# A change to a kernel

A Trainium2 kernel in raw Bass for eight cores. Each change is traced through the code before it is run; then its result is given, and at the end why.

## The inputs

From the reference program:

~~~python
D_MODEL = 1024
BATCH = 4
SEQ = 8192
DEPTH = 1
D_CONV = D_MODEL
CONV_WIDTH = 3
D_POOL = D_MODEL
POOL_WINDOWS = (2, 4, 8, 16)
N_POOL_GROUPS = len(POOL_WINDOWS)
POOL_GROUP = D_POOL // N_POOL_GROUPS
IN_COLS = 3 * D_CONV + D_POOL + 2 * D_MODEL
IN_SPLITS = (D_CONV, 2 * D_CONV, 3 * D_CONV, 3 * D_CONV + D_POOL, 3 * D_CONV + D_POOL + D_MODEL)
N_GROUPS = 8
EXPERTS_PER_GROUP = 8
N_EXPERTS = N_GROUPS * EXPERTS_PER_GROUP
TOP_K = 2
D_EXPERT = 512
MOE_BLOCK = 128
LN_EPS = 1e-5
DEEPNORM_ALPHA = (2.0 * DEPTH) ** 0.25
DEEPNORM_BETA = (8.0 * DEPTH) ** -0.25
N_MOD = 6
def setup_inputs(seed: int = 0) -> dict:
    key = jax.random.key(seed)
    ks = jax.random.split(key, 24)
    L = DEPTH
    beta = DEEPNORM_BETA
    def nrm(k, shape, s):
        return jax.random.normal(k, shape, jnp.float32) * s
    col_scale = jnp.concatenate([
        jnp.full((D_CONV,), beta, jnp.float32), jnp.ones((2 * D_CONV,), jnp.float32),
        jnp.full((D_POOL,), beta, jnp.float32), jnp.ones((2 * D_MODEL,), jnp.float32)])
    return {
        "x": nrm(ks[0], (BATCH, SEQ, D_MODEL), 1.0),
        "c": nrm(ks[1], (BATCH, D_MODEL), 1.0),
        "w_ada": nrm(ks[2], (L, D_MODEL, N_MOD * D_MODEL), 0.1 * D_MODEL ** -0.5),
        "b_ada": nrm(ks[3], (L, N_MOD * D_MODEL), 0.01),
        "w_in": nrm(ks[4], (L, D_MODEL, IN_COLS), D_MODEL ** -0.5) * col_scale,
        "conv_w": nrm(ks[5], (L, CONV_WIDTH, D_CONV), CONV_WIDTH ** -0.5),
        "w_out_conv": nrm(ks[6], (L, D_CONV, D_MODEL), beta * D_CONV ** -0.5),
        "w_pool": nrm(ks[7], (L, N_POOL_GROUPS, POOL_GROUP, POOL_GROUP), beta * POOL_GROUP ** -0.5),
        "pool_scale": 1.0 + nrm(ks[8], (L, D_POOL), 0.1),
        "w_o": nrm(ks[9], (L, D_MODEL, D_MODEL), beta * D_MODEL ** -0.5),
        "ln1_g": 1.0 + nrm(ks[10], (L, D_MODEL), 0.05),
        "ln1_b": nrm(ks[11], (L, D_MODEL), 0.02),
        "w_group": nrm(ks[12], (L, D_MODEL, N_GROUPS), D_MODEL ** -0.5),
        "b_group": nrm(ks[13], (L, N_GROUPS), 0.01),
        "w_router": nrm(ks[14], (L, D_MODEL, N_EXPERTS), D_MODEL ** -0.5),
        "b_router": nrm(ks[15], (L, N_GROUPS, EXPERTS_PER_GROUP), 0.01),
        "w_gate": nrm(ks[16], (L, N_EXPERTS, D_MODEL, D_EXPERT), D_MODEL ** -0.5),
        "w_up": nrm(ks[17], (L, N_EXPERTS, D_MODEL, D_EXPERT), beta * D_MODEL ** -0.5),
        "w_down": nrm(ks[18], (L, N_EXPERTS, D_EXPERT, D_MODEL), beta * D_EXPERT ** -0.5),
        "ln2_g": 1.0 + nrm(ks[19], (L, D_MODEL), 0.05),
        "ln2_b": nrm(ks[20], (L, D_MODEL), 0.02),
    }
~~~

## The kernel

This version passes the check below. Parts that the changes do not touch are left out, as marked.

~~~python
import contextlib
import dataclasses
import numpy as np
import concourse.bass as bass
import concourse.mybir as mybir
from concourse.bass_utils import run_bass_kernel_spmd
F32 = mybir.dt.float32
BF16 = mybir.dt.bfloat16
I32 = mybir.dt.int32
AF = mybir.ActivationFunctionType
ALU = mybir.AluOpType
AX = mybir.AxisListType
NCORES = 8
D = 1024
KD = 8
SEQ = 8192
TOK = 4096
HL = 16
T = 256
NT = TOK // T
NSUB = TOK // 128
NEXP = 64
DEXP = 512
CAP = 256
NBLK = NEXP * CAP // 128
# ... lines 26 to 29 left out
NPRE = 32
# ... lines 31 to 39 left out
def psum_order():
    ring = []
    def mixer(key):
        ring.append((key, mixer.n % 7))
        mixer.n += 1
    mixer.n = 0
    def conv(i, c0):
        mixer(("pv", i, c0))
        mixer(("pc", i, c0))
        mixer(("pb", i, c0))
    def wo(j):
        mixer(("wo", j, 0))
        mixer(("wo", j, 1))
    def route(j):
# ... lines 54 to 60 stand in the diff
            mixer(("hc", 0))
        conv(i, 0)
        if i == 1:
            for hh in range(2):
                mixer(("g1", hh))
            mixer(("rb",))
        if i > 0:
            wo(j0)
        conv(i, 2)
        if i > 0:
            wo(j1)
        if i == 0:
            mixer(("hc", 1))
        conv(i, 4)
        if i > 0:
            route(j0)
        conv(i, 6)
        if i == 0:
            mixer(("hp", 0))
            mixer(("hp", 1))
        mixer(("pp", i, 0))
        mixer(("pp", i, 2))
        if i > 0:
            route(j1)
        mixer(("pp", i, 4))
        mixer(("pp", i, 6))
# ... lines 87 to 98 stand in the diff
    for e in range(-1, NEXP):
        if e + 1 < NEXP:
            for b in range(2):
                for hh in range(2):
                    moe(("xb", (e + 1) * 2 + b, hh))
        if e >= 0:
            for f in range(4):
                moe(("gu", e, f))
            for b in range(2):
                for hh in range(2):
                    moe(("dn", e * 2 + b, hh))
        if e == 4:
            moe(("ad5",))
# ... lines 112 to 119 stand in the diff
        return nc.dram_tensor(name, list(shape), dt, kind="ExternalInput").ap()
    xs = din("xs", [TOK, D])
    xT = din("xT", [NT, 128, KD * T])
    xTh = din("xTh", [128, KD * HL])
    cvec = din("cvec", [128, KD])
    hm = din("hm", [128, 1])
    icnt = din("icnt", [128, 4 * T])
    w_ada = din("w_ada", [24, 128, KD * 256])
# ... lines 128 to 142 left out
    w_gate = din("w_gate", [NEXP, 128, KD * DEXP])
    w_up = din("w_up", [NEXP, 128, KD * DEXP])
    w_down = din("w_down", [NEXP, 128, 4 * D])
    out = nc.dram_tensor("out", [TOK, D], F32, kind="ExternalOutput").ap()
    n_dram = nc.dram_tensor("n_dram", [TOK, D], F32, kind="Internal").ap()
    rows_dram = nc.dram_tensor("rows_dram", [NEXP * CAP, D], F32, kind="Internal").ap()
    tokbuf = nc.dram_tensor("tokbuf", [NEXP * CAP, 1], F32, kind="Internal").ap()
    wgb = nc.dram_tensor("wgb", [NPRE, 128, KD * DEXP], BF16, kind="Internal").ap()
    wub = nc.dram_tensor("wub", [NPRE, 128, KD * DEXP], BF16, kind="Internal").ap()
    wdb = nc.dram_tensor("wdb", [NPRE, 128, 4 * D], BF16, kind="Internal").ap()
    AW = 53150
    with contextlib.ExitStack() as es:
        arena = es.enter_context(nc.sbuf_tensor("arena", [128, AW], F32))
        psb = [es.enter_context(nc.psum_tensor("ps%d" % b, [128, 512], F32))[:, :] for b in range(8)]
        def sem(name):
# ... lines 158 to 164 stand in the diff
            n = min(b, 7)
            count[n] += 1
            use[key] = Use(place[b], mm[n], ev[n], count[n])
        st = {"off": 0}
        def alloc(n, dt=F32):
            words = (n + 1) // 2 if dt == BF16 else n
            words = (words + 1) // 2 * 2
            a = arena[:, st["off"]:st["off"] + words]
            st["off"] += words
            assert st["off"] <= AW, st["off"]
            if dt != F32:
                a = a.bitcast(dt)
            return a[:, 0:n]
        def alloc_pair(n):
# ... lines 179 to 185 stand in the diff
        tokidi = alloc(NSUB, I32)
        tokidf = alloc(NSUB)
        epst = alloc(1)
        cvt = alloc(KD)
        cst = alloc(KD, BF16)
        modT = alloc(48)
        badT = alloc(48)
# ... lines 193 to 203 left out
        brt = alloc(72)
        uTh = alloc(KD * HL, BF16).rearrange("p (k n) -> p k n", k=KD)
        iota8 = alloc(8)
        mhalf = alloc(1)
        mone = alloc(1)
        iota8i = alloc(8, I32)
        S1f = alloc(NSUB)
# ... lines 211 to 217 stand in the diff
        wov = alloc(KD * D, BF16).rearrange("p (k n) -> p k n", k=KD)
        wa = [w.rearrange("p k n -> p (k n)").rearrange("p (q k n) -> p q k n", q=4, k=KD) for w in (wocv, wov)]
        wplv = alloc(4 * 2 * 256, BF16).rearrange("p (g k n) -> p g k n", g=4, k=2)
        wrtv = alloc(KD * 72).rearrange("p (k n) -> p k n", k=KD)
        bc_g1 = alloc(D)
        nTv = alloc(D).rearrange("p (k n) -> p k n", k=KD)
        wp = [t.bitcast(BF16).rearrange("p (k n) -> p k n", k=KD) for t in (nTv.rearrange("p k n -> p (k n)"), bc_g1)]
# ... lines 225 to 248 left out
        sg = [alloc(512), alloc(512)]
        wtmp = arena[:, st["off"] - 1024:st["off"] - 1024 + KD * 72].rearrange("p (k n) -> p k n", k=KD)
        m1b = [alloc(T), alloc(T)]
        m2b = alloc(T)
        lg = alloc(72)
        mx8 = alloc(8)
        gi8 = alloc(8, mybir.dt.uint32)
# ... lines 256 to 262 stand in the diff
        el = alloc(8)
        em8 = alloc(8)
        ei8 = alloc(8, mybir.dt.uint32)
        eif = alloc(2)
# ... lines 267 to 275 stand in the diff
        zer = t1p.rearrange("p c n -> p (c n)")[:, 0:128]
        print("SBUF words of the mixer:", st["off"], "of", AW)
        st["off"] = persist_end
        wexp = []
        for sl in range(3):
            a = alloc(KD * DEXP, BF16)
            b = alloc(KD * DEXP, BF16)
            c = alloc(4 * D, BF16)
            wexp.append((a.rearrange("p (k n) -> p k n", k=KD), b.rearrange("p (k n) -> p k n", k=KD),
                         c.rearrange("p (k n) -> p k n", k=4)))
        xg = [alloc(D) for _ in range(4)]
        xbT = [alloc(KD * CAP, BF16).rearrange("p (k n) -> p k n", k=KD) for _ in range(2)]
        sgt = [alloc(CAP), alloc(CAP)]
        actT = [alloc(4 * CAP, BF16).rearrange("p (k n) -> p k n", k=4) for _ in range(2)]
# ... lines 290 to 329 left out
        zer_ready = sem("zer_ready")
# ... lines 331 to 346 left out
        gm_done = sem("gm_done")
        st_done = sem("st_done")
        mv_done = sem("mv_done")
        rs_done = sem("rs_done")
        nb_done = sem("nb_done")
        n_ready = sem("n_ready")
        n_st = [sem("n_st%d" % s) for s in range(3)]
# ... lines 354 to 359 stand in the diff
        mixer_end = sem("mixer_end")
        tkl_ld = sem("tkl_ld")
        tix_ready = sem("tix_ready")
        xg_zero = sem("xg_zero")
        wexp_ld = [[sem("wexp%s_ld%d" % (m, s)) for m in ("gu", "d")] for s in range(3)]
        wexp_cast = [[sem("wexp%s_cast%d" % (m, s)) for m in ("gu", "d")] for s in range(3)]
        xg_ld = [sem("xg_ld%d" % s) for s in range(4)]
# ... lines 367 to 383 left out
        fmv_done = sem("fmv_done")
        fsd_done = sem("fsd_done")
        frs_done = sem("frs_done")
        fnb_done = sem("fnb_done")
        fn_done = sem("fn_done")
        fg_done = sem("fg_done")
        fo_done = sem("fo_done")
# ... lines 391 to 400 stand in the diff
            def group(u):
                if u.n > 1:
                    pe.wait_ge(u.ev, u.n - 1)
                return u.ap
            def ada_piece(w, col):
                for cc in range(2):
                    for k in range(KD):
                        ins = pe.matmul(out=psb[7][:, col + cc:col + cc + 1], lhsT=w[:, k, cc * 128:(cc + 1) * 128],
# ... lines 409 to 419 left out
            def inproj_pair(key, i, cidx0):
                u = use[key]
# ... lines 422 to 472 left out
                    pe.wait_ge(h.ev, h.n)
                if j == 0:
                    pe.wait_ge(wrt_ready, 1)
                for k in range(KD):
                    ins = pe.matmul(out=ps, lhsT=nTv[:, k, :], rhs=wrtv[:, k, :], start=(k == 0), stop=(k == KD - 1))
                ins.then_inc(u.mm, 1)
            def route_c(j):
# ... lines 480 to 489 stand in the diff
                pe.wait_ge(win_ld[(32 + e) // 4], 16)
                pe.wait_ge(win_ld[(40 + e) // 4], 16)
                inproj_half(ps[:, 0:256], 32 + e, uTv[i % 2])
                inproj_half(ps[:, 256:512], 40 + e, uTv[i % 2]).then_inc(u.mm, 1)
                u = use["oc", i, e]
                ps = group(u)
                if e == 0:
# ... lines 497 to 515 left out
            for i in range(NT):
                j0, j1 = (i - 1) * 2, (i - 1) * 2 + 1
# ... lines 518 to 522 left out
                if i == 1:
                    for hh in range(2):
# ... lines 525 to 527 left out
                        for kk in range(4):
                            ins = pe.matmul(out=ps[:, kk * 128:(kk + 1) * 128], lhsT=ones, rhs=dgs[:, hh * 4 + kk, :],
# ... lines 530 to 534 left out
                    for k in range(KD):
                        ins = pe.matmul(out=ps[:, 0:72], lhsT=ones, rhs=wtmp[:, k, :], start=(k == 0), stop=(k == KD - 1))
                    ins.then_inc(u.mm, 1)
                if i > 0:
                    project(j0)
                conv(i, 2)
                if i > 0:
                    project(j1)
# ... lines 543 to 545 left out
                if i > 0:
                    route_a(j0)
                conv(i, 6)
                if i == 0:
                    halo_pool(0)
                    halo_pool(1)
                inproj_pair(("pp", i, 0), i, 24)
                if i > 0:
                    route_b(j0)
                inproj_pair(("pp", i, 2), i, 26)
# ... lines 556 to 563 stand in the diff
                for e in range(KD):
                    merge_gates(i, e)
# ... lines 566 to 573 stand in the diff
            for j in (NSUB - 2, NSUB - 1):
                project(j)
            for j in (NSUB - 2, NSUB - 1):
                route_a(j)
                route_b(j)
                route_c(j)
            pe.drain().then_inc(mixer_end, 1)
            def moe_prep(e):
# ... lines 582 to 592 left out
            def moe_ffn(e):
                wg_, wu_, wd_ = wexp[e % 3]
                if e < NPRE:
                    lg_, ld_ = wexp_ld[e % 3]
                    nld = 16 * (e // 3 + 1)
                else:
                    lg_, ld_ = wexp_cast[e % 3]
                    nld = 16 * ((e - NPRE) // 3 + 1)
# ... lines 601 to 650 left out
            for hh in range(2):
                u = use["g2", hh]
                ps = group(u)
                for kk in range(4):
                    kc = hh * 4 + kk
                    pe.wait_ge(dg2_ready, kc + 1)
                    ins = pe.matmul(out=ps[:, kk * 128:(kk + 1) * 128], lhsT=ones, rhs=dgs2[kc % 2], start=True, stop=True)
# ... lines 658 to 661 left out
        def _(a):
# ... lines 663 to 718 left out
            def route_a(j):
                if j > 0:
                    p = use["lg", j - 1]
                    a.wait_ge(p.mm, p.n)
                for hh in range(2):
                    u = use["hT", j, hh]
                    a.wait_ge(u.mm, u.n)
                    a.copy(out=nTv[:, hh * 4:(hh + 1) * 4, :],
# ... lines 727 to 735 stand in the diff
                if n >= 2:
                    p = use["oc", (n - 2) // KD, (n - 2) % KD]
                    a.wait_ge(p.ev, p.n)
                if i == 1 and e == 0:
                    p = use["rb",]
                    a.wait_ge(p.mm, p.n)
                a.wait_ge(u.mm, u.n)
                a.activation(out=sg[e % 2], in_=u.ap, func=AF.Sigmoid).then_inc(u.ev, 1)
            def rows_bcast(name, dst):
                for hh in range(2):
                    u = use[name, hh]
                    a.wait_ge(u.mm, u.n)
                    a.copy(out=dst[:, hh * 512:(hh + 1) * 512], in_=u.ap).then_inc(u.ev, 1)
            a.wait_ge(small_ld, 8 * 16)
            a.activation(out=cst, in_=cvt, func=AF.Silu).then_inc(cs_ready, 1)
            for i in range(NT):
                j0, j1 = (i - 1) * 2, (i - 1) * 2 + 1
# ... lines 753 to 759 left out
                if i > 0:
                    normalise(j0)
# ... lines 762 to 764 left out
                if i > 0:
                    normalise(j1)
                    route_a(j0)
# ... lines 768 to 772 left out
                if i > 0:
                    route_b(j0)
                pool(i, 2)
                if i > 0:
                    route_a(j1)
                pool(i, 4)
                pool(i, 6)
                if i > 0:
                    route_b(j1)
# ... lines 782 to 829 left out
            def stage1(j):
                b = j % NBUF
                a.wait_ge(r1_ld[b], 16 * (j // NBUF + 1))
                a.activation(out=r1b[b], in_=r1b[b], func=AF.Identity, scale=W1[:, j:j + 1]).then_inc(r1w_done, 1)
# ... lines 834 to 846 left out
        def _(v):
            steps = {"pl": 0}
            def halo_conv(h):
# ... lines 850 to 852 left out
                v.scalar_tensor_tensor(out=zcar[:, h * 8:(h + 1) * 8], in0=u.ap[:, 8:16], scalar=hmt[:, 0:1], in1=hav,
                                       op0=ALU.mult, op1=ALU.mult).then_inc(u.ev, 1)
            def conv(i, c0):
# ... lines 856 to 865 left out
                v.tensor_tensor(out=ztp[:, :, 2:T + 2], in0=u.ap.rearrange("p (c n) -> p c n", c=2), in1=avp,
                                op=ALU.mult).then_inc(u.ev, 1)
                v.wait_ge(u.ev, u.n)
                v.wait_ge(t1_done, q + 1)
                for ii in range(2):
                    c = c0 + ii
                    v.scalar_tensor_tensor(out=t2p[:, ii, :], in0=ztp[:, ii, 1:T + 1],
                                           scalar=cw[:, c * 3 + 1:c * 3 + 2], in1=t1p[:, ii, :],
                                           op0=ALU.mult, op1=ALU.add).then_inc(t2_done, 1)
                for ii in range(2):
                    c = c0 + ii
                    v.wait_ge(t2_done, 2 * q + ii + 1)
                    ins = v.scalar_tensor_tensor(out=t1p[:, ii, :], in0=ztp[:, ii, 0:T], scalar=cw[:, c * 3:c * 3 + 1],
                                                 in1=t2p[:, ii, :], op0=ALU.mult, op1=ALU.add)
# ... lines 880 to 886 left out
                v.tensor_tensor(out=yaTv[:, c0:c0 + 2, :], in0=b.ap.rearrange("p (c n) -> p c n", c=2), in1=t1p,
                                op=ALU.mult).then_inc(b.ev, 1)
            def pool(i, c0):
                q = i * 4 + c0 // 2
                L = T + 15
                gi = c0 // 2
                w = WINS[gi]
# ... lines 894 to 900 left out
                while step < w:
# ... lines 902 to 904 left out
                    v.tensor_tensor(out=nb[:, :, nlo:L], in0=cur[:, :, nlo:L], in1=cur[:, :, nlo - step:L - step],
                                    op=ALU.add).then_inc(pl_step, 1)
# ... lines 907 to 912 left out
                if i == 0:
                    nb = ptm[ti]
                    v.wait_ge(ict_ld, 16)
                    v.tensor_tensor(out=nb[:, :, 15:L], in0=cur[:, :, 15:L],
                                    in1=ict[:, gi * T:(gi + 1) * T].unsqueeze(1).to_broadcast([128, 2, T]),
                                    op=ALU.mult).then_inc(pl_step, 1)
# ... lines 919 to 922 left out
                else:
                    v.scalar_tensor_tensor(out=poTv[:, c0:c0 + 2, :], in0=cur[:, :, 15:L], scalar=1.0 / w,
                                           in1=pbp[:, :, 15:L], op0=ALU.mult, op1=ALU.subtract).then_inc(po_done, 1)
            def residual(j):
                x = xres[j % 3]
                v.wait_ge(xres_ld[j % 3], 16 * (j // 3 + 1))
                for hh in range(2):
# ... lines 930 to 934 left out
                    v.tensor_tensor(out=u.ap, in0=u.ap, in1=bc_g1[:, hh * 512:(hh + 1) * 512],
                                    op=ALU.mult).then_inc(gm_done, 1)
                for hh in range(2):
# ... lines 938 to 940 left out
                    v.scalar_tensor_tensor(out=half, in0=half, scalar=ALPHA, in1=u.ap, op0=ALU.mult,
                                           op1=ALU.add).then_inc(u.ev, 1)
# ... lines 943 to 951 left out
            def route_b(j):
                def done(what):
                    v.wait_ge(rt, rtn(j, what))
                g3 = gsel.unsqueeze(2).to_broadcast([128, 8, 8])
                u = use["lg", j]
                v.wait_ge(u.mm, u.n)
                v.tensor_tensor(out=lg, in0=u.ap, in1=brt, op=ALU.add).then_inc(u.ev, 1)
                v.wait_ge(u.ev, u.n)
                v.max(out=mx8, in_=lg[:, 0:8]).then_inc(rt, 1)
                done("mx8")
                v.max_index(out=gi8, in_max=mx8, in_values=lg[:, 0:8]).then_inc(rt, 1)
                done("gi")
                v.tensor_copy(out=gif, in_=gi8[:, 0:1]).then_inc(rt, 1)
                done("gif")
                if j > 0:
                    v.wait_ge(ex_done, j)
                v.tensor_scalar(out=t9[:, 0:8], in0=lg[:, 0:8], scalar1=mx8[:, 0:1], scalar2=None, op0=ALU.subtract)
                v.tensor_scalar(out=gsel, in0=iota8, scalar1=gif[:, 0:1], scalar2=None, op0=ALU.is_equal).then_inc(rt, 1)
                done("gsel")
                v.tensor_tensor(out=t64.rearrange("p (g e) -> p g e", g=8),
                                in0=lg[:, 8:72].rearrange("p (g e) -> p g e", g=8), in1=g3, op=ALU.mult).then_inc(rt, 1)
                done("t64")
                v.tensor_reduce(out=el, in_=t64.rearrange("p (g e) -> p e g", g=8), axis=AX.X, op=ALU.add).then_inc(rt, 1)
                done("el")
                v.max(out=em8, in_=el).then_inc(rt, 1)
                done("em8")
                v.max_index(out=ei8, in_max=em8, in_values=el).then_inc(rt, 1)
                v.tensor_tensor(out=t9[:, 8:9], in0=em8[:, 1:2], in1=em8[:, 0:1], op=ALU.subtract).then_inc(rt, 1)
# ... lines 980 to 990 stand in the diff
                v.tensor_tensor(out=A1.rearrange("p (g e) -> p g e", g=8), in0=g3,
                                in1=oh1.unsqueeze(1).to_broadcast([128, 8, 8]), op=ALU.mult)
                v.tensor_tensor(out=A2o.rearrange("p (g e) -> p g e", g=8), in0=g3,
                                in1=oh2.unsqueeze(1).to_broadcast([128, 8, 8]), op=ALU.mult).then_inc(a12_done, 1)
# ... lines 995 to 1024 stand in the diff
                v.wait_ge(h.ev, h.n)
                v.wait_ge(me_done, i * KD + e)
                v.wait_ge(u.mm, u.n)
                v.tensor_tensor(out=m1b[e % 2], in0=u.ap[:, 0:256], in1=sg[e % 2][:, 0:256], op=ALU.mult)
                v.scalar_tensor_tensor(out=m2b, in0=u.ap[:, 256:512], scalar=psc[:, e:e + 1], in1=sg[e % 2][:, 256:512],
                                       op0=ALU.mult, op1=ALU.mult).then_inc(u.ev, 1)
            v.wait_ge(ada_done, 2)
            v.wait_ge(small_ld, 8 * 16)
            v.tensor_tensor(out=sh1, in0=psb[7][:, 0:8], in1=badT[:, 0:8], op=ALU.add)
            v.scalar_tensor_tensor(out=sc1p, in0=psb[7][:, 8:16], scalar=1.0, in1=badT[:, 8:16], op0=ALU.add,
                                   op1=ALU.add).then_inc(mod1_ready, 1)
            for i in range(NT):
                j0, j1 = (i - 1) * 2, (i - 1) * 2 + 1
# ... lines 1038 to 1040 left out
                if i == 1:
                    v.wait_ge(ada_done, 11)
                    v.tensor_tensor(out=modT[:, 16:40], in0=psb[7][:, 16:40], in1=badT[:, 16:40],
                                    op=ALU.add).then_inc(mod_step, 1)
                    v.wait_ge(mod_step, 1)
                    v.tensor_scalar_add(out=g1p, in0=modT[:, 16:24], scalar1=1.0).then_inc(mod_step, 1)
                    v.scalar_tensor_tensor(out=A2, in0=modT[:, 32:40], scalar=1.0, in1=l1gT, op0=ALU.add, op1=ALU.mult)
                    v.scalar_tensor_tensor(out=B2, in0=modT[:, 32:40], scalar=1.0, in1=l1bT, op0=ALU.add,
                                           op1=ALU.mult).then_inc(mod_step, 1)
# ... lines 1050 to 1054 left out
                    v.tensor_tensor(out=B2, in0=B2, in1=modT[:, 24:32], op=ALU.add).then_inc(mod_step, 1)
# ... lines 1056 to 1068 left out
                    v.tensor_tensor(out=brt, in0=brt, in1=u.ap[:, 0:72], op=ALU.add).then_inc(u.ev, 1)
                    v.wait_ge(u.ev, u.n)
                if i > 0:
                    residual(j0)
                conv(i, 2)
                if i > 0:
                    residual(j1)
                if i == 0:
                    halo_conv(1)
                conv(i, 4)
                conv(i, 6)
                pool(i, 0)
# ... lines 1081 to 1096 stand in the diff
                route_b(j)
                route_c(j)
            v.drain().then_inc(mixer_end, 1)
            def moe_prep(e):
                for b in range(2):
                    blk = e * 2 + b
                    u = use["xb", blk, 1]
                    if e >= 2 and b == 0:
# ... lines 1105 to 1107 left out
                    for kk in range(4):
                        kc = 4 + kk
                        ins = v.tensor_scalar(out=xbT[e % 2][:, kc, b * 128:(b + 1) * 128],
                                              in0=u.ap[:, kk * 128:(kk + 1) * 128], scalar1=A2[:, kc:kc + 1],
                                              scalar2=B2[:, kc:kc + 1], op0=ALU.mult, op1=ALU.add)
                    ins.then_inc(u.ev, 1)
            def moe_ffn(e):
                for f in range(4):
# ... lines 1116 to 1120 left out
                    v.tensor_tensor(out=actT[e % 2][:, f, :], in0=u.ap[:, 256:512], in1=sgt[f % 2],
                                    op=ALU.mult).then_inc(u.ev, 1)
# ... lines 1123 to 1139 left out
            for e in range(NEXP):
# ... lines 1141 to 1143 left out
                if e == 4:
                    u = use["ad5",]
                    v.wait_ge(u.mm, u.n)
                    v.scalar_tensor_tensor(out=g2p, in0=u.ap[:, 0:8], scalar=1.0, in1=badT[:, 40:48], op0=ALU.add,
                                           op1=ALU.add).then_inc(u.ev, 1)
# ... lines 1149 to 1152 left out
            v.tensor_copy(out=S2i, in_=S2f).then_inc(slot_ready, 1)
# ... lines 1154 to 1161 left out
            def stage1(j):
# ... lines 1163 to 1165 left out
                v.scalar_tensor_tensor(out=r2b[b], in0=r2b[b], scalar=W2[:, j:j + 1], in1=r1b[b], op0=ALU.mult,
                                       op1=ALU.add).then_inc(r2w_done, 1)
# ... lines 1168 to 1171 left out
                v.tensor_tensor(out=r2b[b], in0=r2b[b], in1=bc_g2, op=ALU.mult).then_inc(r2g_done, 1)
            def stage2(j):
# ... lines 1174 to 1181 left out
                v.reciprocal(out=rstd2, in_=rstd2).then_inc(frs_done, 1)
                v.wait_ge(frs_done, j + 1)
                v.scalar_tensor_tensor(out=nb2, in0=mvt2[:, 0:1], scalar=-1.0, in1=rstd2, op0=ALU.mult,
                                       op1=ALU.mult).then_inc(fnb_done, 1)
                v.wait_ge(fn_done, j + 1)
                v.tensor_tensor(out=r1b[b], in0=r1b[b], in1=bl2g, op=ALU.mult).then_inc(fg_done, 1)
                v.wait_ge(fg_done, j + 1)
                v.tensor_tensor(out=r1b[b], in0=r1b[b], in1=bl2b, op=ALU.add).then_inc(fo_done, 1)
# ... lines 1190 to 1192 left out
                if j + 1 < NSUB:
                    stage1(j + 1)
                stage2(j)
        @block.gpsimd
        def _(g):
            top = g.to_reg(TOK - 1)
            g.memset(ident, 1.0).then_inc(zer_ready, 1)
# ... lines 1200 to 1210 stand in the diff
            g.memset(Acc, 0.0)
            g.iota(eCi, pattern=[[CAP, 64]], base=0, channel_multiplier=0)
            g.iota(iota8i, pattern=[[1, 8]], base=0, channel_multiplier=0)
            g.iota(tokidi, pattern=[[128, NSUB]], base=0, channel_multiplier=1).then_inc(zer_ready, 1)
            g.wait_ge(zer_ready, 3)
            g.tensor_copy(out=eC, in_=eCi)
            g.tensor_copy(out=iota8, in_=iota8i)
# ... lines 1218 to 1224 left out
                g.dma_start(out=wp[n % 2], in_=w_ada[12 + n].rearrange("p (k n) -> p k n", k=KD)).then_inc(wp_ld[n % 2], 16)
            def modulate(i):
                g.wait_ge(xT_ld, 16 * (i + 1))
                if i >= 2:
                    p = use["gate", i - 2, 7]
                    g.wait_ge(p.mm, p.n)
                for k in range(KD):
# ... lines 1232 to 1247 stand in the diff
                    g.indirect_dma_start(out=tokbuf, out_offset=bass.IndirectOffsetOnAxis(ap=si, axis=0),
                                         in_=tokidf[:, j:j + 1], in_offset=None).then_inc(sc_done[j % 4], 16)
                g.wait_ge(acc_done, j + 1)
            def rstd_of(j):
                g.wait_ge(mv_done, j + 1)
                g.wait_ge(nb_done, j)
                g.tensor_tensor(out=nmu, in0=mvt[j % 2][:, 0:1], in1=mone, op=ALU.mult)
                g.tensor_tensor(out=vpe, in0=mvt[j % 2][:, 1:2], in1=epst, op=ALU.add).then_inc(rs_done, 1)
# ... lines 1256 to 1260 left out
                g.tensor_tensor(out=nbm[j % 2], in0=nmu, in1=rstd[j % 2], op=ALU.mult).then_inc(nb_done, 1)
            def merge(i, e):
# ... lines 1263 to 1268 left out
                g.tensor_tensor(out=meTv[:, e, :], in0=m1b[e % 2], in1=m2b, op=ALU.add).then_inc(me_done, 1)
# ... lines 1270 to 1274 left out
            g.memset(zer, 1.0e6).then_inc(zer_ready, 1)
# ... lines 1276 to 1283 left out
            for k in range(KD):
                ins = g.tensor_scalar(out=uTh[:, k, :], in0=xhv[:, k, :], scalar1=sc1p[:, k:k + 1], scalar2=sh1[:, k:k + 1],
                                      op0=ALU.mult, op1=ALU.add)
            ins.then_inc(uh_ready, 1)
            modulate(0)
            g.wait_ge(uh_ready, 1)
            for i in range(NT):
# ... lines 1291 to 1302 stand in the diff
                    merge(i, e)
# ... lines 1304 to 1311 stand in the diff
            for j in (NSUB - 2, NSUB - 1):
                rstd_of(j)
            for j in (NSUB - 2, NSUB - 1):
                route_c(j)
            for s in range(4):
                g.wait_ge(sc_done[s], 32 * (NSUB // 4))
            g.wait_ge(pre_done, 16 * 3 * NPRE)
            g.drain().then_inc(mixer_end, 1)
            def load_expert(e):
                for m, (dst, src) in enumerate(zip(wexp[e % 3], (w_gate, w_up, w_down))):
                    g.dma_start(out=dst, in_=src[e].rearrange("p (k n) -> p k n", n=dst.shape[2])).then_inc(wexp_cast[e % 3][m // 2], 16)
            def gather_block(blk):
                g.indirect_dma_start(
                    out=xg[blk % 4], out_offset=None, in_=n_dram,
                    in_offset=bass.IndirectOffsetOnAxis(ap=tix[:, blk:blk + 1], axis=0),
# ... lines 1327 to 1344 left out
            for e in range(NEXP):
                if NPRE <= e + 2 < NEXP:
# ... lines 1347 to 1358 left out
            def load_rows(j):
# ... lines 1360 to 1362 left out
                for r, si, ld in ((r1b, S1i, r1_ld), (r2b, S2i, r2_ld)):
                    g.indirect_dma_start(out=r[b], out_offset=None, in_=rows_dram,
                                         in_offset=bass.IndirectOffsetOnAxis(ap=si[:, j:j + 1], axis=0)
                                         ).then_inc(ld[b], 16)
            def stage1(j):
                b = j % NBUF
                g.wait_ge(nr_ld[b], 16 * (j // NBUF + 1))
                g.tensor_tensor(out=nrb[b], in0=nrb[b], in1=bl1g, op=ALU.mult).then_inc(nrm_done, 1)
                g.wait_ge(nrm_done, j + 1)
                g.tensor_tensor(out=nrb[b], in0=nrb[b], in1=bl1b, op=ALU.add).then_inc(nra_done, 1)
                g.wait_ge(nra_done, j + 1)
                g.wait_ge(r2g_done, j + 1)
                g.tensor_tensor(out=r2b[b], in0=r2b[b], in1=nrb[b], op=ALU.add).then_inc(zs_done, 1)
# ... lines 1376 to 1385 left out
        def _(q):
            for dst, src in ((cvt, cvec), (badT, b_adaT), (l1gT, ln1gT), (l1bT, ln1bT), (cw, cwT), (psc, pscT), (hmt, hm),
                             (brt, b_rt.partition_broadcast(128))):
                q.dma_start(out=dst, in_=src).then_inc(small_ld, 16)
            q.dma_start(out=wrtv, in_=w_rt.rearrange("p (k n) -> p k n", k=KD)).then_inc(wrt_ld, 16)
            q.dma_start(out=ict, in_=icnt).then_inc(ict_ld, 16)
            q.wait_ge(zer_ready, 4)
# ... lines 1393 to 1403 left out
            for i in range(1, NT + 1):
                if i + 1 < NT:
# ... lines 1406 to 1416 left out
            def load_expert(e):
                for m, (dst, src) in enumerate(zip(wexp[e % 3], (wgb, wub, wdb))):
                    q.dma_start(out=dst, in_=src[e].rearrange("p (k n) -> p k n", n=dst.shape[2])).then_inc(wexp_ld[e % 3][m // 2], 16)
# ... lines 1420 to 1425 left out
            for e in range(NEXP):
                if e + 2 < NPRE:
# ... lines 1428 to 1440 left out
            for dst, src in ((bl1g, ln1g), (bl1b, ln1b), (bl2g, ln2g), (bl2b, ln2b)):
                q.dma_start(out=dst, in_=src.partition_broadcast(128)).then_inc(bl_ld, 16)
# ... lines 1443 to 1458 left out
def _prep_inputs(inputs):
# ... lines 1460 to 1466 left out
    w_rt = np.concatenate([f(inputs["w_group"][0]), f(inputs["w_router"][0])], axis=1)
    shared = {
# ... lines 1469 to 1484 left out
        "w_gate": expert(f(inputs["w_gate"][0])),
        "w_up": expert(f(inputs["w_up"][0])),
        "w_down": expert(f(inputs["w_down"][0])),
    }
    in_maps = []
    for r in range(NCORES):
# ... lines 1491 to 1493 left out
        tt = np.arange(T) + t0 + 1
        ic = np.concatenate([1.0 / np.minimum(tt, w) for w in WINS]).astype(np.float32)
# ... lines 1496 to 1498 left out
        m["xT"] = np.ascontiguousarray(xc.reshape(NT, T, KD, 128).transpose(0, 3, 2, 1).reshape(NT, 128, KD * T))
        m["xTh"] = np.ascontiguousarray(halo.reshape(HL, KD, 128).transpose(2, 1, 0).reshape(128, KD * HL))
        m["cvec"] = col(c[b])
        m["hm"] = np.full((128, 1), float(hf), np.float32)
        m["icnt"] = np.ascontiguousarray(np.broadcast_to(ic[None, :], (128, 4 * T)))
        in_maps.append(m)
    return in_maps
def kernel(**inputs):
# ... lines 1507 to 1512 left out
    return np.concatenate(outs, axis=0).reshape(4, SEQ, D)
~~~

## The check

Each version is built for the chip and then run in the instruction-level simulator with its race detector on. The run must end, and the outputs must be finite and agree with the reference within bounds. A version can fail by a data race, a semaphore race, a deadlock, NaN or inf, wrong values, a read of memory that it has not written, or a refusal by the build. The simulator fills memory that was never written with NaN and refuses most reads of bytes that still belong to an earlier tile. The race detector takes semaphore waits and drains, with what follows from them, as order. Queue order serves between TensorE's matmuls and transposes, except in the row-tile case below; on another engine it does not order a compute instruction's write after an earlier compute instruction's read, whatever the distance. It also counts as data races, when nothing orders them, two engines on one PSUM bank and 32-partition quadrant, reads included; two matmuls from different row tiles of one tiling mode into one bank and quadrant; and two Pool instructions in which different Q7 cores both read or both write the same 16 partitions, the cores being counted from each operand's start partition. A wait on an engine's compute instruction covers its earlier compute instructions. Most reads of SBUF or PSUM bytes last written under another tensor's name are refused, padding included.

## Change 1, to the kernel above

~~~diff
--- before.py
+++ after.py
@@ -54,7 +54,6 @@
         mixer(("hT", j, 0))
         mixer(("hT", j, 1))
         ring.append((("lg", j), 7))
-        ring.append((("rk", j), 8))
     for i in range(NT):
         j0, j1 = (i - 1) * 2, (i - 1) * 2 + 1
         if i == 0:
@@ -87,12 +86,15 @@
         for e in range(KD):
             mixer(("gate", i, e))
             mixer(("oc", i, e))
+            if i > 0 and e in (0, 3):
+                mixer(("rk", j0 if e == 0 else j1))
     for j in (NSUB - 2, NSUB - 1):
         wo(j)
     for j in (NSUB - 2, NSUB - 1):
         route(j)
+        mixer(("rk", j))
     def moe(key):
-        ring.append((key, (0, 1, 2, 3, 4, 5, 6, 9)[moe.n % 8]))
+        ring.append((key, (0, 1, 2, 3, 4, 5, 6, 8)[moe.n % 8]))
         moe.n += 1
     moe.n = 0
     moe(("tix",))
@@ -112,8 +114,8 @@
     moe(("g2", 0))
     moe(("g2", 1))
     return ring
-def pre_upto(i):
-    return 0 if i == 0 else (i - 1) * NPRE // (NT - 1)
+PRE_AT = {(i, e): max(0, (i - 1) * KD + e) * 3 * NPRE // ((NT - 1) * KD) if i else 0 for i in range(NT)
+          for e in range(KD + 1)}
 def build_program():
     nc = bass.Bass("TRN2", target_bir_lowering=False)
     def din(name, shape, dt=F32):
@@ -158,7 +160,7 @@
             return es.enter_context(nc.semaphore(name))
         mm = [sem("mm%d" % b) for b in range(8)]
         ev = [sem("ev%d" % b) for b in range(8)]
-        place = psb[:7] + [psb[7][:, 0:72], psb[7][:, 0:64], psb[7]]
+        place = psb[:7] + [psb[7][:, 0:72], psb[7]]
         use = {}
         count = [0] * 8
         for key, b in psum_order():
@@ -179,7 +181,6 @@
             n2 = (n + 1) // 2 * 2
             return alloc(2 * n2).rearrange("p (c n) -> p c n", c=2)[:, :, 0:n]
         ident = alloc(128)
-        ustr = alloc(128)
         ones = alloc(128)
         eC = alloc(64)
         eCi = alloc(64, I32)
@@ -211,7 +212,9 @@
         S2f = alloc(NSUB)
         W1 = alloc(NSUB)
         W2 = alloc(NSUB)
-        Acc = alloc(64)
+        Acc = alloc(64, BF16)
+        ustrb = alloc(128, BF16)
+        onesb = alloc(128, BF16)
         persist_end = st["off"]
         winq = alloc(KD * NCOLS, BF16).rearrange("p (q k n) -> p q k n", q=12, k=KD)
         wocv = alloc(KD * D, BF16).rearrange("p (k n) -> p k n", k=KD)
@@ -256,7 +259,7 @@
         gif = alloc(1)
         gsel = alloc(8)
         t9 = alloc(9)
-        ex9 = alloc(9)
+        ex9s = [alloc(9), alloc(9)]
         sme = alloc(1)
         t64 = alloc(64)
         t64b = alloc(64)
@@ -267,9 +270,9 @@
         oh1 = alloc(8)
         oh2 = alloc(8)
         wA = alloc(1)
-        A1 = alloc(64)
-        A2o = alloc(64)
-        Aoh = alloc(64)
+        A1s = [alloc(64), alloc(64)]
+        A2os = [alloc(64), alloc(64)]
+        Aohs = [alloc(64, BF16), alloc(64, BF16)]
         RC = alloc(64)
         s1is = [alloc(1, I32) for _ in range(4)]
         s2is = [alloc(1, I32) for _ in range(4)]
@@ -354,6 +357,7 @@
         rt = sem("rt")
         ex_done = sem("ex_done")
         a12_done = sem("a12_done")
+        rp = sem("rp")
         acc_done = sem("acc_done")
         sc_done = [sem("sc_done%d" % s) for s in range(4)]
         pre_done = sem("pre_done")
@@ -391,10 +395,12 @@
         out_st = [sem("out_st%d" % s) for s in range(NBUF)]
         block = es.enter_context(nc.Block())
         RT = {k: n + 1 for n, k in enumerate((
-            "mx8", "gi", "gif", "gsel", "t64", "el", "em8", "ei", "t9", "oh", "aoh_in", "aoh",
-            "sme", "den", "w1", "w2", "tt", "sf", "si"))}
+            "mx8", "gi", "gif", "gsel", "t64", "el", "em8", "ei", "t9", "oh", "aoh_in", "aoh"))}
+        RP = {k: n + 1 for n, k in enumerate(("sme", "den", "w1", "w2", "tt", "sf", "si"))}
         def rtn(j, what):
             return j * len(RT) + RT[what]
+        def rpn(j, what):
+            return j * len(RP) + RP[what]
         n_stored = [16 * ((NSUB - s + 2) // 3) for s in range(3)]
         @block.tensor
         def _(pe):
@@ -480,10 +486,10 @@
                 u = use["rk", j]
                 ps = group(u)
                 pe.wait_ge(rt, rtn(j, "aoh"))
-                pe.matmul(out=ps, lhsT=ustr, rhs=Aoh, start=True, stop=False)
+                pe.matmul(out=ps[:, 0:64], lhsT=ustrb, rhs=Aohs[j % 2], start=True, stop=False)
                 if j > 0:
                     pe.wait_ge(acc_done, j)
-                pe.matmul(out=ps, lhsT=ones, rhs=Acc, start=False, stop=True).then_inc(u.mm, 1)
+                pe.matmul(out=ps[:, 0:64], lhsT=onesb, rhs=Acc, start=False, stop=True).then_inc(u.mm, 1)
             def merge_gates(i, e):
                 u = use["gate", i, e]
                 ps = group(u)
@@ -556,8 +562,6 @@
                 if i > 0:
                     route_a(j1)
                 inproj_pair(("pp", i, 4), i, 28)
-                if i > 0:
-                    route_c(j0)
                 inproj_pair(("pp", i, 6), i, 30)
                 if i > 0:
                     route_b(j1)
@@ -566,8 +570,8 @@
                     if i == 0:
                         pe.wait_ge(wp_ld[e % 2], 16 * (e // 2 + 1))
                         ada_piece(wp[e % 2], 24 + e * 2).then_inc(ada_done, 1)
-                    if i > 0 and e == 1:
-                        route_c(j1)
+                    if i > 0 and e in (0, 3):
+                        route_c(j0 if e == 0 else j1)
                 if i == 0:
                     pe.wait_ge(wa_ld[1], 32)
                     ada_chunk(wa[1], 2).then_inc(ada_done, 1)
@@ -727,9 +731,9 @@
                            in_=u.ap.rearrange("p (k n) -> p k n", k=4)).then_inc(u.ev, 1)
             def route_b(j):
                 a.wait_ge(rt, rtn(j, "t9"))
-                if j > 0:
-                    a.wait_ge(rt, rtn(j - 1, "w2"))
-                a.activation(out=ex9, in_=t9, func=AF.Exp).then_inc(ex_done, 1)
+                if j > 1:
+                    a.wait_ge(rp, rpn(j - 2, "w2"))
+                a.activation(out=ex9s[j % 2], in_=t9, func=AF.Exp).then_inc(ex_done, 1)
             def gates(i, e):
                 n = i * KD + e
                 u = use["gate", i, e]
@@ -980,11 +984,12 @@
                 done("ei")
                 v.tensor_copy(out=eif, in_=ei8[:, 0:2]).then_inc(rt, 1)
                 done("oh")
-                if j > 0:
-                    p = use["rk", j - 1]
+                A1, A2o, Aoh = A1s[j % 2], A2os[j % 2], Aohs[j % 2]
+                if j > 1:
+                    p = use["rk", j - 2]
                     v.wait_ge(p.mm, p.n)
-                    v.wait_ge(acc_done, j)
-                    v.wait_ge(rt, rtn(j - 1, "tt"))
+                    v.wait_ge(acc_done, j - 1)
+                    v.wait_ge(rp, rpn(j - 2, "tt"))
                 v.tensor_scalar(out=oh1, in0=iota8, scalar1=eif[:, 0:1], scalar2=None, op0=ALU.is_equal)
                 v.tensor_scalar(out=oh2, in0=iota8, scalar1=eif[:, 1:2], scalar2=None, op0=ALU.is_equal).then_inc(rt, 1)
                 done("aoh_in")
@@ -995,30 +1000,32 @@
                 v.wait_ge(a12_done, j + 1)
                 v.tensor_tensor(out=Aoh, in0=A1, in1=A2o, op=ALU.add).then_inc(rt, 1)
             def route_c(j):
+                A1, A2o, ex9 = A1s[j % 2], A2os[j % 2], ex9s[j % 2]
                 v.wait_ge(ex_done, j + 1)
-                v.reduce_sum(out=sme, in_=ex9[:, 0:8], axis=AX.X).then_inc(rt, 1)
-                v.wait_ge(rt, rtn(j, "sme"))
+                v.wait_ge(rp, j * len(RP))
+                v.reduce_sum(out=sme, in_=ex9[:, 0:8], axis=AX.X).then_inc(rp, 1)
+                v.wait_ge(rp, rpn(j, "sme"))
                 v.scalar_tensor_tensor(out=wA, in0=ex9[:, 8:9], scalar=1.0, in1=sme, op0=ALU.add,
-                                       op1=ALU.mult).then_inc(rt, 1)
-                v.wait_ge(rt, rtn(j, "den"))
-                v.reciprocal(out=W1[:, j:j + 1], in_=wA).then_inc(rt, 1)
-                v.wait_ge(rt, rtn(j, "w1"))
-                v.tensor_tensor(out=W2[:, j:j + 1], in0=ex9[:, 8:9], in1=W1[:, j:j + 1], op=ALU.mult).then_inc(rt, 1)
+                                       op1=ALU.mult).then_inc(rp, 1)
+                v.wait_ge(rp, rpn(j, "den"))
+                v.reciprocal(out=W1[:, j:j + 1], in_=wA).then_inc(rp, 1)
+                v.wait_ge(rp, rpn(j, "w1"))
+                v.tensor_tensor(out=W2[:, j:j + 1], in0=ex9[:, 8:9], in1=W1[:, j:j + 1], op=ALU.mult).then_inc(rp, 1)
                 u = use["rk", j]
                 v.wait_ge(u.mm, u.n)
-                v.scalar_tensor_tensor(out=RC, in0=u.ap, scalar=float(CAP - 1), in1=eC, op0=ALU.min,
+                v.scalar_tensor_tensor(out=RC, in0=u.ap[:, 0:64], scalar=float(CAP - 1), in1=eC, op0=ALU.min,
                                        op1=ALU.add).then_inc(u.ev, 1)
                 v.wait_ge(u.ev, u.n)
                 v.tensor_tensor(out=t64, in0=A1, in1=RC, op=ALU.mult)
-                v.tensor_tensor(out=t64b, in0=A2o, in1=RC, op=ALU.mult).then_inc(rt, 1)
-                v.wait_ge(rt, rtn(j, "tt"))
+                v.tensor_tensor(out=t64b, in0=A2o, in1=RC, op=ALU.mult).then_inc(rp, 1)
+                v.wait_ge(rp, rpn(j, "tt"))
                 v.reduce_sum(out=S1f[:, j:j + 1], in_=t64, axis=AX.X)
-                v.reduce_sum(out=S2f[:, j:j + 1], in_=t64b, axis=AX.X).then_inc(rt, 1)
-                v.wait_ge(rt, rtn(j, "sf"))
+                v.reduce_sum(out=S2f[:, j:j + 1], in_=t64b, axis=AX.X).then_inc(rp, 1)
+                v.wait_ge(rp, rpn(j, "sf"))
                 if j >= 4:
                     v.wait_ge(sc_done[j % 4], 32 * (j // 4))
                 v.tensor_copy(out=s1is[j % 4], in_=S1f[:, j:j + 1])
-                v.tensor_copy(out=s2is[j % 4], in_=S2f[:, j:j + 1]).then_inc(rt, 1)
+                v.tensor_copy(out=s2is[j % 4], in_=S2f[:, j:j + 1]).then_inc(rp, 1)
             def merge(i, e):
                 u = use["oc", i, e]
                 h = use["gate", i, e]
@@ -1081,16 +1088,14 @@
                 if i > 0:
                     route_b(j0)
                 pool(i, 2)
-                if i > 0:
-                    route_c(j0)
                 pool(i, 4)
                 pool(i, 6)
                 if i > 0:
                     route_b(j1)
                 for e in range(KD):
                     merge(i, e)
-                    if i > 0 and e == 1:
-                        route_c(j1)
+                    if i > 0 and e in (0, 3):
+                        route_c(j0 if e == 0 else j1)
             for j in (NSUB - 2, NSUB - 1):
                 residual(j)
             for j in (NSUB - 2, NSUB - 1):
@@ -1200,11 +1205,12 @@
             g.wait_ge(zer_ready, 1)
             g.affine_select(out=ident, in_=ident, pattern=[[-1, 128]], compare_op=ALU.is_equal, fill=0.0, base=0,
                             channel_multiplier=1)
-            g.memset(ustr, 1.0).then_inc(zer_ready, 1)
+            g.memset(ustrb, 1.0).then_inc(zer_ready, 1)
             g.wait_ge(zer_ready, 2)
-            g.affine_select(out=ustr, in_=ustr, pattern=[[1, 128]], compare_op=ALU.is_gt, fill=0.0, base=0,
+            g.affine_select(out=ustrb, in_=ustrb, pattern=[[1, 128]], compare_op=ALU.is_gt, fill=0.0, base=0,
                             channel_multiplier=-1)
             g.memset(ones, 1.0)
+            g.memset(onesb, 1.0)
             g.memset(epst, EPS)
             g.memset(mhalf, -0.5)
             g.memset(mone, -1.0)
@@ -1232,16 +1238,17 @@
                     ins = g.tensor_scalar(out=uTv[i % 2][:, k, :], in0=xTv[:, k, :], scalar1=sc1p[:, k:k + 1],
                                           scalar2=sh1[:, k:k + 1], op0=ALU.mult, op1=ALU.add)
                 ins.then_inc(u_ready, 1)
-            def precast(e):
-                for dst, src in ((wgb, w_gate), (wub, w_up), (wdb, w_down)):
-                    g.dma_start(out=dst[e].rearrange("p (a n) -> a p n", a=4),
-                                in_=src[e].rearrange("p (a n) -> a p n", a=4)).then_inc(pre_done, 16)
+            def precast(n):
+                dst, src = ((wgb, w_gate), (wub, w_up), (wdb, w_down))[n % 3]
+                g.dma_start(out=dst[n // 3].rearrange("p n -> (p n)").rearrange("(a p n) -> p a n", a=4, p=128),
+                            in_=src[n // 3].rearrange("p n -> (p n)").rearrange("(a p n) -> p a n", a=4, p=128)
+                            ).then_inc(pre_done, 16)
             def route_c(j):
                 g.wait_ge(rt, rtn(j, "aoh"))
                 u = use["rk", j]
                 g.wait_ge(u.mm, u.n)
-                g.tensor_tensor(out=Acc, in0=Acc, in1=Aoh, op=ALU.add).then_inc(acc_done, 1)
-                g.wait_ge(rt, rtn(j, "si"))
+                g.tensor_tensor(out=Acc, in0=Acc, in1=Aohs[j % 2], op=ALU.add).then_inc(acc_done, 1)
+                g.wait_ge(rp, rpn(j, "si"))
                 if j == 0:
                     g.wait_ge(tok_init, 16)
                 for si in (s1is[j % 4], s2is[j % 4]):
@@ -1291,12 +1298,9 @@
                 j0, j1 = (i - 1) * 2, (i - 1) * 2 + 1
                 if i + 1 < NT:
                     modulate(i + 1)
-                for e in range(pre_upto(i), pre_upto(i + 1)):
-                    precast(e)
                 if i > 0:
                     rstd_of(j0)
                     rstd_of(j1)
-                    route_c(j0)
                 for e in range(KD):
                     if i == 0 and e == 0:
                         g.wait_ge(po_done, 4)
@@ -1304,8 +1308,10 @@
                     if i == 0 and e < 6:
                         g.wait_ge(ada_done, 3 + e)
                         load_piece(e + 2)
-                    if i > 0 and e == 1:
-                        route_c(j1)
+                    if i > 0 and e in (0, 3):
+                        route_c(j0 if e == 0 else j1)
+                    for n in range(PRE_AT[i, e], PRE_AT[i, e + 1]):
+                        precast(n)
                 if i == 0:
                     g.wait_ge(ada_done, 11)
                     g.dma_start(out=wov, in_=w_o.rearrange("p (k n) -> p k n", k=KD)).then_inc(wo_ld, 16)
~~~

### Trace

1. Hunks in order.
- `psum_order`: `rk` leaves bank 7 and joins the 7-bank mixer ring after `oc` at e = 0 and e = 3, or after each tail `route`. The moe slot index goes from 9 to 8.
- `pre_upto` becomes the table `PRE_AT`, counted in single matrices.
- `place` loses the 64-column entry.
- `ustr` becomes the bf16 `ustrb`; `onesb` is new; `Acc` is bf16.
- `ex9`, `A1`, `A2o`, `Aoh` are doubled by j % 2, and `Aoh` becomes bf16.
- Semaphore `rp` is new; `RT` shrinks to 12 names and `RP` has 7.
- PE, DVE and Pool all move `route_c` into the merge loop at e = 0 and e = 3.
- ACT and DVE waits move from j-1 to j-2.
- Pool setup writes `ustrb` and `onesb`. `precast(n)` copies one matrix through a flattened view.

2. Ring and places. `place` now has indices 0 to 6, 7 (`psb[7][:, 0:72]`) and 8 (`psb[7]`), and the moe tuple uses 8. `min(b, 7)` maps both of the last to bank 7. Keys `rk` 0..29 come from i = 1..15, and 30, 31 from the tail. Each is created once.

3. Does PE issue order match the ring? The ring per e is gate, oc, then `rk`. PE runs `merge_gates(i, e)` and then `route_c(j0 if e == 0 else j1)`. In the tail it runs route_a, route_b, route_c per j, and the ring gives hT, hT, lg, rk. They match, so `pe.wait_ge(u.ev, u.n - 1)` always refers to an earlier PE group.

4. Can the ring close a cycle? After `rk(j0)` come gate1, oc1, gate2, oc2, gate3, oc3, then `rk(j1)`, which is seven later and on the same bank. It waits for `ev` of `rk(j0)`, which DVE gives in `route_c(j0)` before `merge(i, 1)`. oc(i, 3) reuses the bank of oc(i, 0), freed by `merge(i, 0)`. `rk(j0)` itself reuses the bank of `("pp", i, 2)`, whose pool work precedes `route_b(j1)` on DVE. Each slot is freed by work that needs nothing later from PE.

5. Cross-engine waits for i = 8 (j0 = 14, j1 = 15). PE `rk(14)` needs rt aoh(14), which DVE gives before its merges, and `acc_done` 14, given by Pool's `route_c(13)` at i = 7, e = 3. DVE `route_c(14)` follows `merge(8, 0)`. `merge(8, 1)` needs `me_done` 65, which Pool gives in `merge(8, 0)` before its own `route_c(14)`. Pool then waits for rp si(14), which DVE reaches without Pool's help except `sc_done[2]` at 96. Scatters of j = 2, 6 and 10 supply that. No cycle arises.

6. First and last trips. For j = 0 and 1 the j-2 waits are skipped, and both buffers of each pair are fresh. In the tail, DVE `route_b(30)` waits for `rk(28).mm`, `acc_done` 29 and rp tt(28), all from i = 15. ACT's `route_b(30)` needs w2(28), also from i = 15. `route_b(31)` on DVE needs `ex_done` 31, which is exp(30), dependent on t9(30) and w2(28). The tail ACT lines are left out, but the printed waits of its `route_b` are satisfied.

7. Counts of rt. The increments of `route_b` are mx8, gi, gif, gsel, t64, el, em8, ei, t9 (column 8), eif ("oh"), oh2 ("aoh_in"), Aoh: 12, equal to `len(RT)`. The increments of rp are sme, den, w1, w2, tt, sf, si: 7. Could route_b(j1)'s first rt increment satisfy a wait for aoh(j0)? All rt increments come from DVE, a strict FIFO per the Trainium skill's PSUM page, and the 12th is Aoh's. The rp stream is also closed between tiles by `v.wait_ge(rp, j * len(RP))`.

8. Single-copy scratch now shared by `route_b(j0)`, `route_b(j1)`, `route_c(j0)`. DVE queue order does not cover a write after a read, so each reader needs a wait.
- `lg`: readers end at the t64 product, done("t64").
- `mx8`, `gif`: covered by done("gsel"). `gi8`: done("gif").
- `gsel`: last read by A1/A2o, covered by `a12_done` j+1.
- `el`, `em8`: covered by done("ei") and done("oh"). `ei8`: done("oh").
- `eif`: done("aoh_in"). `oh1`, `oh2`: `a12_done`.
- `t9`: `ex_done` j before the rewrite.
- `t64`: used by both. `route_b` reads it in the `el` reduce, closed by done("el"). `route_c` reads it for `S1f`, and `rpn(j, "sf")` waits on the next DVE instruction, covering it. Both directions hold.

9. Scratch of `route_c`. `sme`, `wA` and `RC` are rewritten after `rp >= j*7`, so every earlier reader has finished. `t64b` likewise. `s1is[j % 4]` waits for `sc_done` at 32*(j//4), and Pool adds 32 per visit to a slot.

10. Doubled buffers. `A1s[j % 2]` and `A2os` are read by the Aoh add of j-2, closed through PE's aoh wait and `p.mm`, and by the RC products, closed by rp tt(j-2). `Aohs[j % 2]` is read by PE (`p.mm` of j-2) and by Pool's add, the (j-1)th `acc_done`; `v.wait_ge(acc_done, j - 1)` is that count. `ex9s[j % 2]` is last read by W2 of j-2, and ACT waits for rp w2(j-2). No off-by-one appears.

11. `Acc`. PE reads it in `rk(j)` after `acc_done` j. Pool rewrites it only after `rk(j).mm`. The next add follows `g.wait_ge(acc_done, j + 1)`. Holds.

12. Bank 7 without `rk`. lg(j) now waits only for lg(j-1)'s `ev`, given by DVE's `lg` add. No other mixer group lies there for i > 0, and the `ada` columns are read at the start of i = 1, before `residual(0)`, on which nTv and hence lg(0) depend.

13. `rk` in a full bank. The matmuls write `ps[:, 0:64]` and DVE reads the same 64 columns, so nothing unwritten is read. start=True clears the bank's bits, but the bank has no other open group. `place` removal leaves no 64-column mismatch.

14. Values and legality. `ustrb`, `onesb` hold 0 and 1. `Aoh` is 0 or 1, and `Acc` per partition and expert is at most 32, all exact in bf16. Sums are FP32 in PSUM. Both operands of each matmul are bf16. The Pool add is an elementwise `tensor_tensor`, not a reduction, and Pool touches no PSUM here.

15. First writes. `ustrb` is memset, `zer_ready` 2 is awaited, then selected. `onesb` and `Acc` are written before the iota that raises `zer_ready` to 3, which Pool awaits. PE reaches `rk(0)` only after later Pool products such as `me_done` of i = 0 through DVE, so the writes are ordered.

16. `precast`. `PRE_AT[i, 8]` = i*8*96//120 equals `PRE_AT[i+1, 0]`; it is 0 at i = 1, e = 0 and 96 at i = 15, e = 8. So n runs 0..95 once, and `pre_done` ends at 96*16 = `16 * 3 * NPRE`. Each matrix has 128*4096 = 524288 elements = 4*128*1024, and both sides use the same flattening, so the copy is element for element. The cast is issued from Pool, as the DMA page of the Trainium skill requires. Removing `pre_upto` leaves no printed use of it.

17. Space. Persistent words change by -128 - 32 + 64 + 64 = -32. Mixer scratch adds 10 + 64 + 64 + 0 = 138. Net +106 words (424 bytes) against `AW = 53150`. Lines 225 to 248 are left out, so the total cannot be formed. This remains a small risk.

18. Weighing. No race, cycle, bad count or value error was found. The riskiest new access is `route_b(j)` overwriting `Aohs[j % 2]` while Pool may still add it; `v.wait_ge(acc_done, j - 1)` together with `p.mm` closes it. The remaining doubt is the unseen space total and hidden lines. The forecast is a pass.

Verdict before the run: it passes the check (chance of passing: 85 in 100).

### Result

The version passed the check. It also gave the right result on a Trainium2 chip.

## Why change 1 passed

A near version deadlocked:

~~~text
DeadlockException: Deadlock detected!
simulate(): machine quiescent with 5 timeline(s) still parked — deadlock:
  Core 0: DVE waits for an instruction of its own.
  Core 0: DVE is stuck at I-23050 (EventSemaphore, just before kernel.py:963): rt (Sem176) is 13 and must be >= 20. DVE I-23051 (MaxIndex, kernel.py:963) would add 1, but comes 1 instruction after this wait, on the same engine; 594 more instructions would add to it.
  Core 0: PE is stuck at I-1615 (EventSemaphore, just before kernel.py:420): ev0 (Sem108) is 9 and must be >= 10. ACT I-18947 (Activation, kernel.py:744) would add 1, but comes 6 instructions after I-18941, where ACT is stuck; 184 more instructions would add to it.
[cut]
~~~

From that version to this one (the hunks that bear on the fault; 2 others are left out):

~~~diff
--- before.py
+++ after.py
@@ -271,7 +271,7 @@
         oh2 = alloc(8)
         wA = alloc(1)
-        A1 = alloc(64)
-        A2o = alloc(64)
-        Aoh = alloc(64, BF16)
+        A1s = [alloc(64), alloc(64)]
+        A2os = [alloc(64), alloc(64)]
+        Aohs = [alloc(64, BF16), alloc(64, BF16)]
         RC = alloc(64)
         s1is = [alloc(1, I32) for _ in range(4)]
@@ -358,4 +358,5 @@
         ex_done = sem("ex_done")
         a12_done = sem("a12_done")
+        rp = sem("rp")
         acc_done = sem("acc_done")
         sc_done = [sem("sc_done%d" % s) for s in range(4)]
@@ -395,8 +396,10 @@
         block = es.enter_context(nc.Block())
         RT = {k: n + 1 for n, k in enumerate((
-            "mx8", "gi", "gif", "gsel", "t64", "el", "em8", "ei", "t9", "oh", "aoh_in", "aoh",
-            "sme", "den", "w1", "w2", "tt", "sf", "si"))}
+            "mx8", "gi", "gif", "gsel", "t64", "el", "em8", "ei", "t9", "oh", "aoh_in", "aoh"))}
+        RP = {k: n + 1 for n, k in enumerate(("sme", "den", "w1", "w2", "tt", "sf", "si"))}
         def rtn(j, what):
             return j * len(RT) + RT[what]
+        def rpn(j, what):
+            return j * len(RP) + RP[what]
         n_stored = [16 * ((NSUB - s + 2) // 3) for s in range(3)]
         @block.tensor
@@ -729,7 +732,7 @@
             def route_b(j):
                 a.wait_ge(rt, rtn(j, "t9"))
-                if j > 0:
-                    a.wait_ge(rt, rtn(j - 1, "w2"))
-                a.activation(out=ex9, in_=t9, func=AF.Exp).then_inc(ex_done, 1)
+                if j > 1:
+                    a.wait_ge(rp, rpn(j - 2, "w2"))
+                a.activation(out=ex9s[j % 2], in_=t9, func=AF.Exp).then_inc(ex_done, 1)
             def gates(i, e):
                 n = i * KD + e
@@ -982,9 +985,10 @@
                 v.tensor_copy(out=eif, in_=ei8[:, 0:2]).then_inc(rt, 1)
                 done("oh")
-                if j > 0:
-                    p = use["rk", j - 1]
+                A1, A2o, Aoh = A1s[j % 2], A2os[j % 2], Aohs[j % 2]
+                if j > 1:
+                    p = use["rk", j - 2]
                     v.wait_ge(p.mm, p.n)
-                    v.wait_ge(acc_done, j)
-                    v.wait_ge(rt, rtn(j - 1, "tt"))
+                    v.wait_ge(acc_done, j - 1)
+                    v.wait_ge(rp, rpn(j - 2, "tt"))
                 v.tensor_scalar(out=oh1, in0=iota8, scalar1=eif[:, 0:1], scalar2=None, op0=ALU.is_equal)
                 v.tensor_scalar(out=oh2, in0=iota8, scalar1=eif[:, 1:2], scalar2=None, op0=ALU.is_equal).then_inc(rt, 1)
@@ -997,13 +1001,15 @@
                 v.tensor_tensor(out=Aoh, in0=A1, in1=A2o, op=ALU.add).then_inc(rt, 1)
             def route_c(j):
+                A1, A2o, ex9 = A1s[j % 2], A2os[j % 2], ex9s[j % 2]
                 v.wait_ge(ex_done, j + 1)
-                v.reduce_sum(out=sme, in_=ex9[:, 0:8], axis=AX.X).then_inc(rt, 1)
-                v.wait_ge(rt, rtn(j, "sme"))
+                v.wait_ge(rp, j * len(RP))
+                v.reduce_sum(out=sme, in_=ex9[:, 0:8], axis=AX.X).then_inc(rp, 1)
+                v.wait_ge(rp, rpn(j, "sme"))
                 v.scalar_tensor_tensor(out=wA, in0=ex9[:, 8:9], scalar=1.0, in1=sme, op0=ALU.add,
-                                       op1=ALU.mult).then_inc(rt, 1)
-                v.wait_ge(rt, rtn(j, "den"))
-                v.reciprocal(out=W1[:, j:j + 1], in_=wA).then_inc(rt, 1)
-                v.wait_ge(rt, rtn(j, "w1"))
-                v.tensor_tensor(out=W2[:, j:j + 1], in0=ex9[:, 8:9], in1=W1[:, j:j + 1], op=ALU.mult).then_inc(rt, 1)
+                                       op1=ALU.mult).then_inc(rp, 1)
+                v.wait_ge(rp, rpn(j, "den"))
+                v.reciprocal(out=W1[:, j:j + 1], in_=wA).then_inc(rp, 1)
+                v.wait_ge(rp, rpn(j, "w1"))
+                v.tensor_tensor(out=W2[:, j:j + 1], in0=ex9[:, 8:9], in1=W1[:, j:j + 1], op=ALU.mult).then_inc(rp, 1)
                 u = use["rk", j]
                 v.wait_ge(u.mm, u.n)
@@ -1012,13 +1018,13 @@
                 v.wait_ge(u.ev, u.n)
                 v.tensor_tensor(out=t64, in0=A1, in1=RC, op=ALU.mult)
-                v.tensor_tensor(out=t64b, in0=A2o, in1=RC, op=ALU.mult).then_inc(rt, 1)
-                v.wait_ge(rt, rtn(j, "tt"))
+                v.tensor_tensor(out=t64b, in0=A2o, in1=RC, op=ALU.mult).then_inc(rp, 1)
+                v.wait_ge(rp, rpn(j, "tt"))
                 v.reduce_sum(out=S1f[:, j:j + 1], in_=t64, axis=AX.X)
-                v.reduce_sum(out=S2f[:, j:j + 1], in_=t64b, axis=AX.X).then_inc(rt, 1)
-                v.wait_ge(rt, rtn(j, "sf"))
+                v.reduce_sum(out=S2f[:, j:j + 1], in_=t64b, axis=AX.X).then_inc(rp, 1)
+                v.wait_ge(rp, rpn(j, "sf"))
                 if j >= 4:
                     v.wait_ge(sc_done[j % 4], 32 * (j // 4))
                 v.tensor_copy(out=s1is[j % 4], in_=S1f[:, j:j + 1])
-                v.tensor_copy(out=s2is[j % 4], in_=S2f[:, j:j + 1]).then_inc(rt, 1)
+                v.tensor_copy(out=s2is[j % 4], in_=S2f[:, j:j + 1]).then_inc(rp, 1)
             def merge(i, e):
                 u = use["oc", i, e]
@@ -1242,6 +1248,6 @@
                 u = use["rk", j]
                 g.wait_ge(u.mm, u.n)
-                g.tensor_tensor(out=Acc, in0=Acc, in1=Aoh, op=ALU.add).then_inc(acc_done, 1)
-                g.wait_ge(rt, rtn(j, "si"))
+                g.tensor_tensor(out=Acc, in0=Acc, in1=Aohs[j % 2], op=ALU.add).then_inc(acc_done, 1)
+                g.wait_ge(rp, rpn(j, "si"))
                 if j == 0:
                     g.wait_ge(tok_init, 16)
~~~

The place most easily broken is the new order on the Vector queue: `route_b(j1)` now runs before `route_c(j0)`. It holds because `route_c` counts on its own semaphore, `rp`, and because `rt` holds only the 12 steps of `route_b`, so `rtn(j, what)` no longer counts steps that are issued later.

The near version kept all 19 names in `RT`. After `route_b(0)` the count is 12; the `mx8` of tile 1 makes it 13. `done("mx8")` for tile 1 then asks for 19 + 1 = 20. The seven missing increments are in `route_c(0)`, behind that wait on the same in-order engine. The message says this: `rt (Sem176) is 13 and must be >= 20`, and DVE waits for an instruction of its own. With 12 names the same wait asks for 13.

The doubled buffers remove a second cycle. With one `Aoh`, `route_b(1)` would wait for `use["rk", j - 1]`, `acc_done` 1 and tile 0's `tt`, and `tt` also comes in the later `route_c(0)`. In the passing version it waits for j - 2, whose `route_c` is already issued. That second cycle alone was not run. The rule comes from the code and the message.

The trace in hindsight. The forecast was right. Step 7 decided it (12 and 7 increments, equal to `len(RT)` and `len(RP)`), with steps 6 and 10 for the j - 2 waits; none says that the old 19-name count would deadlock.

Step 4 holds on a recount. Between `rk(j0)` and `rk(j1)` stand six entries, so `rk(j1)` is seven later and on the same bank. Before `rk(j0)` the ring has pp 0, pp 2, hT, hT of j1, pp 4, pp 6, gate, oc, so the seventh back is `("pp", i, 2)`, as the step says.

Steps 6 and 17 rested partly on left-out lines; the pass settles the space doubt.

To carry over. When one part of a routine is moved behind the next tile's other part on the same engine, recount every wait on a semaphore that both parts raise, and check that its target needs no increment issued after it.
